# A change to a kernel

A Trainium2 kernel in raw Bass. Each change is traced through the code before it is run; then its result is given, and at the end why.

## The inputs

From the reference program:

~~~python
D_MODEL = 1024
BATCH = 1
SEQ = 512
DEPTH = 2
HEAD_DIM = 64
SWA_HEADS = 6
SWA_WIDTH = SWA_HEADS * HEAD_DIM
DILATED_BRANCHES = ((128, 1), (512, 4), (2048, 16))
SWA_BLOCK = 128
S5_CHANNELS = 256
S5_GROUP = 16
S5_GROUPS = S5_CHANNELS // S5_GROUP
S5_STATE = 64
S5_DT_MIN = 1e-3
S5_DT_MAX = 1e-1
MLA_HEADS = 6
MLA_NOPE = 64
MLA_ROPE = 32
MLA_QK = MLA_NOPE + MLA_ROPE
MLA_V = 64
MLA_WIDTH = MLA_HEADS * MLA_V
MLA_Q_LORA = 256
MLA_KV_LORA = 128
ROPE_THETA = 10000.0
ATTN_BLOCK = 128
D_MIX = SWA_WIDTH + S5_CHANNELS + MLA_WIDTH
IN_SPLITS = (SWA_WIDTH, SWA_WIDTH, SWA_WIDTH, S5_CHANNELS, MLA_Q_LORA, MLA_KV_LORA, MLA_ROPE)
IN_COLS = 3 * SWA_WIDTH + S5_CHANNELS + MLA_Q_LORA + MLA_KV_LORA + MLA_ROPE
T5_BUCKETS = 32
T5_MAX_DISTANCE = 2048
PEER_KEYS = 128
PEER_EXPERTS = PEER_KEYS * PEER_KEYS
PEER_HEADS = 8
PEER_TOPK = 16
PEER_DKEY = 256
PEER_BLOCK = 128
EPS = 1e-6
kernel_name = "hybrid_swa_s5_mla_peer_trunk"
~~~

The reference program's inputs, by name, type and shape:

~~~text
x: float32 [1, 512, 1024]
c: float32 [1, 1024]
w_in: float32 [2, 1024, 1824]
w_out: float32 [2, 1024, 1024]
mix_gain: float32 [2, 1024]
norm1_gain: float32 [2, 1024]
norm2_gain: float32 [2, 1024]
w_ada: float32 [2, 1024, 6144]
b_ada: float32 [2, 6144]
rel_bias: float32 [6, 32]
swa_q_gain: float32 [2, 64]
swa_k_gain: float32 [2, 64]
mla_q_lora_gain: float32 [2, 256]
mla_kv_lora_gain: float32 [2, 128]
w_uq: float32 [2, 256, 576]
w_ukv: float32 [2, 128, 768]
mla_q_gain: float32 [2, 96]
mla_k_gain: float32 [2, 96]
s5_a_re: float32 [2, 16, 64]
s5_a_im: float32 [2, 16, 64]
s5_b_re: float32 [2, 16, 64, 16]
s5_b_im: float32 [2, 16, 64, 16]
s5_c_re: float32 [2, 16, 16, 64]
s5_c_im: float32 [2, 16, 16, 64]
s5_d: float32 [2, 256]
s5_log_dt: float32 [2, 16]
w_glu: float32 [2, 256, 256]
b_glu: float32 [2, 256]
peer_wq: float32 [2, 1024, 2048]
peer_subkeys: float32 [2, 8, 2, 128, 128]
peer_u: float32 [2, 16384, 1024]
peer_v: float32 [2, 16384, 1024]
~~~

## The kernel

This version passes the check below. Parts that the changes do not touch are left out, as marked.

~~~python
import math
from contextlib import ExitStack
import numpy as np
import concourse.bass as bass
from concourse import mybir
ALU = mybir.AluOpType
ACT = mybir.ActivationFunctionType
AX = mybir.AxisListType
F32 = mybir.dt.float32
I32 = mybir.dt.int32
U32 = mybir.dt.uint32
P = 128
D = 1024
KD = D // P
S = 512
T = S // P
DEPTH = 2
TILES = DEPTH * T
# ... lines 19 to 22 left out
GROUPS = 16
STATE = 64
GC = 16
SJ = GROUPS * STATE // P
# ... lines 27 to 31 left out
KVLORA = 128
KEYS = 128
EXPERTS = KEYS * KEYS
# ... lines 35 to 42 stand in the diff
EPS = 1e-6
BUCKETS = 32
MAXDIST = 2048
# ... lines 46 to 49 left out
GELU_S = math.sqrt(0.044715)
GELU_T = math.sqrt(2.0 / math.pi)
ROUND = 1.5 * 2.0 ** 23
# ... lines 53 to 71 stand in the diff
                  / np.float32(math.log(MAXDIST / 16)) * np.float32(16)).astype(np.int32)
    bucket = np.where(dist < 16, dist, np.minimum(large, BUCKETS - 1))
    mult = sum(((dist >= 0) & (dist % dil == 0) & (dist <= window)).astype(np.float32)
               for window, dil in BRANCHES)
    rows = np.zeros((BUCKETS + 2, TOEP), np.float32)
    for b in range(BUCKETS):
        rows[b] = (bucket == b) & (dist >= 0)
    rows[BUCKETS] = np.where(mult > 0, np.log(np.maximum(mult, 1)), NEG)
# ... lines 80 to 85 left out
    pack = np.zeros((P, CPW), np.float32)
    pack[:, CP_EYE:CP_EYE + P] = np.eye(P)
    pack[::32, CP_SEL:CP_SEL + P] = 1.0
    pack[:, CP_COS:CP_COS + T * HALFR] = np.cos(ang).astype(np.float32).reshape(T, P, HALFR).transpose(1, 0, 2).reshape(P, -1)
    pack[:, CP_SIN:CP_SIN + T * HALFR] = np.sin(ang).astype(np.float32).reshape(T, P, HALFR).transpose(1, 0, 2).reshape(P, -1)
    means = [1 / HD] * 12 + [1 / QLORA, 1 / KVLORA, 1 / ROPE] + [1 / NOPE] * 6 + [1 / ROPE] * 6 + [1 / NOPE] * 6 + \
# ... lines 92 to 98 stand in the diff
    }
class Link:
    def __init__(self, eng, own):
        self.eng, self.own, self.count = eng, own, {}
    def mark(self, ins, sem=None):
        sem = sem or self.own
        n = self.count[sem.name] = self.count.get(sem.name, 0) + 1
        ins.then_inc(sem, 1)
        return n
    def __call__(self, ins, sem=None):
        n = self.mark(ins, sem)
        self.eng.wait_ge(sem or self.own, n)
class Feed:
    def __init__(self, work):
        self.work = work
        self.due = next(work, None)
    def upto(self, step):
        while self.due is not None and self.due <= step:
            self.due = next(self.work, None)
ADA_IN = {0: (0, 1, 2, 4, 3), 1: (5,), T - 1: (0, 1), T: (2, 4, 3), T + 1: (5,)}
# ... lines 119 to 134 stand in the diff
    order = []
    for j in range(TILES):
        ada = [("ada", l, 4 * r + c) for l, r in ada_rows(j) for c in range(4)]
        wi = [("wi", j, i) for i in range(8)]
        if j == 0:
            order += ada[:8] + wi + ada[8:9] + [("glu", j, 0), ("uk", j, 0)] + ada[9:18]
        else:
            order += wi + ada + [("glu", j, 0), ("uk", j, 0)]
        order += [("wo", j, i) for i in range(4)] + (ada[18:] if j == 0 else []) + [("wq", j, i) for i in range(8)]
    return order
def build(nc, a, out):
    outer = ExitStack()
    with outer:
        def sem(name):
            return outer.enter_context(nc.semaphore(name))
        top = FLOOR
        def place(name, shape, dt=F32, offset=None):
            nonlocal top
            size = -(-4 * math.prod(shape[1:]) // 32) * 32
            if offset is None:
                offset = top
                top += size
            assert offset + size <= CEILING, (name, offset, size)
            return nc.alloc_sbuf_tensor_at(name, shape, dt, offset=offset)
        ringbuf = place("ringbuf", [P, RING, 2 * D])
        MOD = place("MOD", [P, 4, D])
# ... lines 161 to 163 left out
        HT = place("HT", [P, KD, P])
        KTS = place("KTS", [P, 3, S])
        KTM = place("KTM", [QK, HEADS, S])
        VS = place("VS", [P, T, SWA])
        VM = place("VM", [P, T, SWA])
        BW = place("BW", [P, 2, 2, P])
# ... lines 170 to 184 stand in the diff
        MODC = place("MODC", [P, 2, 2, KD])
        MAG = place("MAG", [P, DEPTH, SJ])
        CAR = place("CAR", [P, 2, SJ])
        V0 = place("V0", [P, 24])
        RS = place("RS", [P, 24])
        NT = place("NT", [P, 24])
        VN = place("VN", [P, 2])
        RN = place("RN", [P, 2])
# ... lines 193 to 200 stand in the diff
        base = top
        ZB = [place(f"ZB{i}", [P, 4, P], offset=base + 2048 * i) for i in range(7)]
        YT, SQ5, G5, YB = (place(s, [P, 2, P], offset=base + 1024 * i) for i, s in enumerate(("YT", "SQ5", "G5", "YB")))
        PB = place("PB", [P, 2, S], offset=base)
        PT = place("PT", [P, 2, S], offset=base + 4096)
        BM = place("BM", [P, 2, S], offset=base + 8192)
        QTS = place("QTS", [P, 3, P], offset=base + 12288)
        SQ = place("SQ", [P, D], offset=base + 14336)
        QTM = place("QTM", [QK, HEADS, P], offset=base + 14336)
        CT = place("CT", [P, 3, P], offset=base + 18432)
        QM = place("QM", [P, HEADS, QK], offset=base + 19968)
        KC = place("KC", [P, HEADS, QK], offset=base + 22272)
        UT = place("UT", [P, 2, P], offset=base + 24576)
        PRJ = place("PRJ", [P, 1184], offset=base + 25600)
        R7 = place("R7", [P, 7, ROPE], offset=base + 30336)
        HM = place("HM", [P, D], offset=base + 31232)
        KR = place("KR", [P, 1, ROPE], offset=base + 35328)
# ... lines 218 to 244 stand in the diff
        xmid = nc.dram_tensor("xmid", (TILES, P, D), F32, kind="Internal").ap()
        xend = nc.dram_tensor("xend", (T, P, D), F32, kind="Internal").ap()
        dve_step, act_step, route_step = sem("dve_step"), sem("act_step"), sem("route_step")
        consts, bias_in, lp_in, s5b_in, gb_in = (sem(s) for s in ("consts", "bias_in", "lp_in", "s5b_in", "gb_in"))
        rel_in, bias_rows, bias_copied, bias_stored, skew_in, exp_c, cbc_in = (
            sem(s) for s in ("rel_in", "bias_rows", "bias_copied", "bias_stored", "skew_in", "exp_c", "cbc_in"))
        w_in = [sem(f"w_in{b}") for b in range(2 + FIRST)]
        sk_in = [sem(f"sk_in{b}") for b in range(2)]
# ... lines 253 to 259 stand in the diff
        u_ev, bu_mm, rotated, prod, y_mm, s5_y, s5_sq, s5_z, s5_th, s5_g, s5_gate, s5_yb = (
            sem(f"s5_{s}") for s in ("u_ev", "bu_mm", "rotated", "prod", "y_mm", "y", "sq", "z", "th", "g", "gate", "yb"))
        yb_tp, yb_ev, wi_ev = sem("yb_tp"), sem("yb_ev"), sem("wi_ev")
        sq_c, sq_q, at_rs, cn, cq_tp, ct_ev, swa_n, swa_tp, swa_ev, sq3, v_ev, prep_used, mla_n, mla_tp, mla_ev = (
            sem(f"at_{s}") for s in ("sq_c", "sq_q", "rs", "cn", "cq_tp", "ct_ev", "swa_n", "swa_tp", "swa_ev", "sq3",
                                     "v_ev", "prep_used", "mla_n", "mla_tp", "mla_ev"))
        lg, lmax, pexp, ptp, pev, omm, at_fin = (sem(f"at_{s}") for s in ("lg", "lmax", "pexp", "ptp", "pev", "omm", "fin"))
        mx_ss, mx_rs, mx_n, mx_tp, mx_ev, wo_res = (sem(f"mx_{s}") for s in ("ss", "rs", "n", "tp", "ev", "res"))
        n2_ss, n2_h, n2_tp, n2_ev = (sem(f"n2_{s}") for s in ("ss", "h", "tp", "ev"))
        q_mm, q_ev, s_ev, s_mm = sem("q_mm"), sem("q_ev"), sem("s_ev"), sem("s_mm")
        g_in, g_exp, idx_done = sem("g_in"), sem("g_exp"), sem("idx_done")
        dotted, squared, gated, diag_in, summed = (sem(f"v_{s}") for s in ("dotted", "squared", "gated", "diag_in", "summed"))
        sides_a, sides_d, folded, x_done = (sem(f"f_{s}") for s in ("sides_a", "sides_d", "folded", "x_done"))
        order = chunk_order()
        number = {c: n for n, c in enumerate(order)}
        ada_number = {c: m for m, c in enumerate(x for x in order if x[0] == "ada")}
        first = number[("wi", 1, 0)]
        slot, turn, before, held = [], [], [], {}
# ... lines 278 to 285 left out
        def ada_done(l, r):
            return ada_number[("ada", l, 4 * r + 3)] + 1
        def sp_program(sp):
            stores = {"xm": 0, "xf": 0}
            def chunk(c):
                kind, j, i = c
                n = number[c]
                if before[n] is not None:
# ... lines 294 to 300 stand in the diff
                    src, w = a["p_glu"][l], 2 * S5C
                elif kind == "uk":
                    src, w = a["p_uk"][l], UKW
                else:
                    src, w = a[f"p_{kind}"][l, :, i * CHUNK:(i + 1) * CHUNK], CHUNK
                sp.dma_start(weights(n)[:, 0:w], src).then_inc(w_in[slot[n]], 16)
            def keys(j, i):
                m = PH * j + i
                if m >= 2:
                    sp.wait_ge(s_mm, m - 1)
                sp.dma_start(SKT[:, m % 2, :], a["p_sk"][j // T, :, i * WIDE:(i + 1) * WIDE]).then_inc(sk_in[m % 2], 16)
            def load_s5(l):
                sp.dma_start(S5P[:, :, :].rearrange("p i j -> p (i j)"), a["p_s5a"][l]).then_inc(s5b_in, 16)
# ... lines 314 to 325 left out
            sp.dma_start(ccol[:, 0, :], a["c"].rearrange("a (k p) -> p (a k)", p=P),
                         allow_slow_non_contiguous=True).then_inc(consts, 16)
            sp.dma_start(CPK[:, :], a["c_pack"]).then_inc(consts, 16)
            sp.dma_start(sel[BUCKETS:BUCKETS + 2, :], a["c_sel"][BUCKETS:BUCKETS + 2, :]).then_inc(rel_in, 16)
            sp.dma_start(sel[0:BUCKETS, HEADS:HEADS + 1], a["c_sel"][0:BUCKETS, HEADS:HEADS + 1],
                         allow_slow_non_contiguous=True).then_inc(rel_in, 16)
            sp.dma_start(sel[0:BUCKETS, 0:HEADS], a["rel_bias"].rearrange("h b -> b h"),
# ... lines 333 to 338 stand in the diff
            load_s5(0)
            for i in range(2, 6):
                chunk(order[i])
# ... lines 342 to 352 left out
            for j in range(TILES):
                l, t = divmod(j, T)
                mine = order[number[("wi", j, 0)]:number[("wo", j, 2)]]
                if j == 0:
                    mine = order[16:24]
# ... lines 358 to 408 left out
                if j + 1 < TILES:
                    sp.wait_ge(xm_out, 16 * (j + 1))
                    if j + 1 < T:
                        src = a["x"][0, (j + 1) * P:(j + 2) * P, :]
                    else:
                        sp.wait_ge(xf_out, 16 * (j + 2 - T))
                        src = xend[j + 1 - T]
                    sp.dma_start(XM[:, :], src).then_inc(xm_in, 16)
            store_f(TILES - 2)
            load_f(TILES - 1)
            store_f(TILES - 1)
            sp.wait_ge(xf_out, 16 * TILES)
        def pool_program(pool):
# ... lines 422 to 429 stand in the diff
                if n >= RING:
                    pool.wait_ge(summed, n - RING + 1)
                pool.indirect_dma_start(
                    out=ring[n % RING], out_offset=None, in_=table,
                    in_offset=bass.IndirectOffsetOnAxis(ap=IDX[:, k % 2, s:s + 1], axis=0)).then_inc(ring_in[n % RING], 16)
        def pe_program(pe):
            def ada(chunks, step, bank=4):
                def combine(c):
                    m, r = ada_number[c], c[2] // 4
                    pe.wait_ge(ad_ev, m + 1)
                    if m >= 1:
                        pe.wait_ge(ad_out, m)
                    if r < 2:
                        for h in range(2):
                            last = pe.matmul(PS[:, bank + 1, 2 * h:2 * h + 2], ADP[:, h * P:(h + 1) * P], SEL[:, 0:2],
                                             start=True, stop=True)
                    else:
                        last = pe.matmul(PS[:, bank + 1, 0:WIDE], SEL, ADP[:, :], start=True, stop=True)
                    last.then_inc(ad_mm, 1)
                for i, c in enumerate(chunks):
                    yield step + i // 2
                    n, m = number[c], ada_number[c]
# ... lines 452 to 462 stand in the diff
                for h in range(2):
                    for c in range(2):
                        last = pe.transpose(PS[:, 6 + h, c * P:(c + 1) * P],
                                            BBS[:, c, 4 * h:4 * h + 4, :].rearrange("p j g -> p (j g)"), eye)
                    last.then_inc(bw_tp, 1)
            def tile(j):
# ... lines 469 to 472 left out
                pe.wait_ge(q_ev, PH * j) if j else pe.wait_ge(ad_out, 8)
# ... lines 474 to 480 left out
                pe.wait_ge(n1_ev, KD * (j + 1))
# ... lines 482 to 486 left out
                last.then_inc(w_done, 1)
# ... lines 488 to 494 left out
                if j >= 1:
                    pe.wait_ge(s_ev, PH * j)
# ... lines 497 to 506 left out
                for i in range(1, 8):
# ... lines 508 to 517 left out
                    last.then_inc(w_done, 1)
# ... lines 519 to 536 left out
                if more:
                    pe.wait_ge(ad_out, ada_number[more[-1]] + 1)
# ... lines 539 to 556 left out
                last.then_inc(w_done, 1)
# ... lines 558 to 571 left out
                last.then_inc(w_done, 1)
# ... lines 573 to 641 left out
                for i in range(4):
# ... lines 643 to 645 left out
                    if i == 0:
                        pe.wait_ge(bw_ev, 2 * (l + 2 if j == T - 1 else l + 1))
                        pe.wait_ge(mx_ev, KD * (j + 1))
# ... lines 649 to 654 left out
                    last.then_inc(w_done, 1)
# ... lines 656 to 665 left out
                def score(i):
                    m = PH * j + i
                    pe.wait_ge(q_ev, m + 1)
# ... lines 669 to 673 left out
                    last.then_inc(s_mm, 1)
                for i in range(PH):
# ... lines 676 to 678 left out
                    pe.wait_ge(q_ev, m - 1) if i >= 2 else pe.wait_ge(n2_ev, 2 * (j + 1))
# ... lines 680 to 684 left out
                    last.then_inc(w_done, 1)
# ... lines 686 to 689 left out
            def background():
# ... lines 691 to 696 left out
                pe.wait_ge(cbc_in, 1)
# ... lines 698 to 700 left out
            def pair(k, i):
# ... lines 702 to 707 left out
                for c in range(2):
                    for q in range(2):
                        row = ring[(n + q) % RING]
# ... lines 711 to 718 left out
            def fold_sides(k):
                pe.wait_ge(sides_a, k + 1)
                pe.wait_ge(sides_d, k + 1)
                pe.wait_ge(s_ev, PH * min(k + 2, TILES))
# ... lines 723 to 736 left out
            fold_sides(TILES - 1)
        def act_program(act):
            link = Link(act, act_step)
            def ada_ev(chunks, step, bank=4):
# ... lines 741 to 747 stand in the diff
                    if r == 4:
                        continue
                    act.wait_ge(ad_mm, m + 1)
                    if r < 2:
                        act.activation(MODC[:, l, r, 2 * at_:2 * at_ + 2], PS[:, bank + 1, 0:4:2], ACT.Copy).then_inc(ad_out, 1)
                    else:
                        act.activation(MOD[:, (2, 4, 3, 5).index(r), at_ * WIDE:(at_ + 1) * WIDE], PS[:, bank + 1, 0:WIDE],
                                       ACT.Copy).then_inc(ad_out, 1)
            def setup(l):
                dt, tmp, w, sn, s2 = (K5[:, i, :] for i in range(5))
                act.wait_ge(s5b_in, 64 * (l + 1))
                act.activation(dt, S5P[:, 2, :], ACT.Exp).then_inc(k_act, 1)
# ... lines 760 to 766 left out
                act.wait_ge(tab_f, l + 1)
                link(act.activation(CS[:, :, :], SN[:, :, :], ACT.Sin, scale=TWO_PI / 2))
                act.activation(SN[:, :, :], SN[:, :, :], ACT.Sin, scale=TWO_PI).then_inc(tab, 1)
# ... lines 770 to 777 stand in the diff
                    act.wait_ge(bw_tp, 2 * l + h + 1)
                    act.activation(BW[:, :, h, :], PS[:, 6 + h, 0:2 * P], ACT.Copy).then_inc(bw_ev, 1)
            def head(j, step):
                l = j // T
                if step == 0:
# ... lines 783 to 786 left out
                elif step == 1:
                    act.wait_ge(n1_rs, j + 1)
                    act.activation(HM[:, :], XM[:, :], ACT.Copy, scale=RN[:, 0:1]).then_inc(n1_h, 1)
                elif step == 2:
                    if j:
                        act.wait_ge(w_done, number[("wq", j - 1, 7)] + 1)
                    act.wait_ge(modc, l + 1)
# ... lines 794 to 798 left out
                elif step == 3:
                    act.wait_ge(w_done, number[("wi", j, 0)] + 1)
                    if j >= 2:
                        act.wait_ge(folded, j - 1)
                    act.activation(UT[:, :, :].rearrange("p h n -> p (h n)"), PS[:, 4, 0:WIDE], ACT.Copy).then_inc(u_ev, 1)
            def tile(j):
# ... lines 805 to 822 stand in the diff
                    bw_evac(0)
                    side = ada_ev([("ada", 0, 4 * r + c) for r in (2, 4, 3) for c in range(4)], 0, 0)
                    next(side)
                for i in range(1, 8):
                    yield at(j, 6 + i)
                    w = PIECES[i][1]
                    act.wait_ge(w_done, number[("wi", j, i)] + 1)
# ... lines 830 to 837 left out
                    act.activation(dst, PS[:, 4 + i % 2, 0:w], ACT.Copy).then_inc(wi_ev, 1)
# ... lines 839 to 859 left out
                for c, lo, hi in ((12, 768, 1024), (13, 1024, 1152)):
                    act.activation(PRJ[:, lo:hi], PRJ[:, lo:hi], ACT.Copy, scale=RS[:, c:c + 1]).then_inc(cn, 1)
# ... lines 862 to 873 left out
                act.wait_ge(w_done, number[("glu", j, 0)] + 1)
# ... lines 875 to 879 left out
                act.wait_ge(w_done, number[("uk", j, 0)] + 1)
                act.activation(VM[:, t, :], PS[:, 7, 0:384], ACT.Copy).then_inc(v_ev, 1)
                for bank, lo, w in ((4, 0, 384), (5, 384, 192), (6, 576, 384)):
                    act.activation(SQ[:, lo:lo + w], PS[:, bank, 0:w], ACT.Square).then_inc(sq3, 1)
                yield at(j, 17)
                act.wait_ge(yb_tp, j + 1)
                act.activation(HM[:, SWA:SWA + S5C], PS[:, 7, 0:WIDE], ACT.Copy, scale=0.25).then_inc(yb_ev, 1)
# ... lines 887 to 900 left out
                def evac(i):
# ... lines 902 to 905 left out
                    act.activation(PT[:, i % 2, 0:width], PS[:, 6, 0:width], ACT.Copy).then_inc(pev, 1)
# ... lines 907 to 925 left out
                for c, lo, hi in ((0, 0, SWA), (1, SWA, SWA + S5C), (2, SWA + S5C, D)):
                    act.activation(HM[:, lo:hi], HM[:, lo:hi], ACT.Copy, scale=RS[:, c:c + 1]).then_inc(mx_n, 1)
# ... lines 928 to 944 left out
                for b in range(2):
                    act.wait_ge(n2_tp, 2 * j + b + 1)
                    act.activation(HT[:, 4 * b:4 * b + 4, :].rearrange("p k n -> p (k n)"), PS[:, 4 + b, :],
                                   ACT.Copy).then_inc(n2_ev, 1)
                def score_ev(i):
# ... lines 950 to 970 stand in the diff
                next(first8)
                head(0, 0)
# ... lines 973 to 976 left out
                next(tables0)
                for _ in range(5):
# ... lines 979 to 989 stand in the diff
                for q in range(2):
                    th = link.mark(act.activation(TH[:, b, q:q + 1], SQY[:, b, q:q + 1], ACT.Tanh,
                                                  scale=Y[:, b, q:q + 1], bias=Y[:, b, q:q + 1]))
                act.wait_ge(gated, m + 1)
                act.wait_ge(act_step, th)
                for q in range(2):
                    w = link.mark(act.activation(W[:, b, q:q + 1], TH[:, b, q:q + 1], ACT.Identity,
# ... lines 997 to 1004 left out
            def sides(k):
                act.wait_ge(summed, SLOTS * (k + 1))
                act.activation(SIDES[:, 0, :, :], PS[:, 0:2, :], ACT.Copy).then_inc(sides_a, 1)
# ... lines 1008 to 1010 left out
            for k in range(TILES):
                feed.upto(PHASE[k] - 1)
                for i in range(PAIRS):
                    pair(k, i)
                    if k > 0 and i == 0:
                        sides(k - 1)
                    feed.upto(PHASE[k] + i)
# ... lines 1018 to 1024 stand in the diff
                link(dve.tensor_scalar(y.bitcast(I32), t.bitcast(I32), -1.0, float(0x5F3759DF), ALU.mult, ALU.add))
                for i in range(3):
                    link(dve.tensor_tensor(t, y, y, ALU.mult))
                    link(dve.scalar_tensor_tensor(t, t, -0.5, v, ALU.mult, ALU.mult))
                    last = dve.scalar_tensor_tensor(y, t, 1.5, y, ALU.add, ALU.mult)
                    if i < 2:
# ... lines 1031 to 1044 stand in the diff
                    dve.tensor_scalar(wr[:, half * 320:half * 320 + 320], PS[0:HEADS + 1, 2 + half, 0:320], -1.0, None,
                                      ALU.mult).then_inc(bias_copied, 1)
                norm1(0)
                for _ in setup(0):
                    pass
            def ada(chunks, step, bank=4):
                for i, c in enumerate(chunks):
                    m, l, r, at_ = ada_number[c], c[1], c[2] // 4, c[2] % 4
                    if r == 4:
                        yield step + i // 2
                        row = MOD[:, 1, at_ * WIDE:(at_ + 1) * WIDE]
                        dve.wait_ge(gb_in, 16 * (l + 1))
                        dve.wait_ge(ad_mm, m + 1)
# ... lines 1058 to 1060 left out
                    if (r, at_) == (1, 3):
                        yield step + i // 2
                        dve.wait_ge(ad_out, m + 1)
                        dve.scalar_tensor_tensor(MODC[:, l, 1, :], MODC[:, l, 1, :], 1.0, G1C[:, l, :],
                                                 ALU.add, ALU.mult).then_inc(modc, 1)
# ... lines 1066 to 1130 left out
            def tile(j):
# ... lines 1132 to 1200 left out
                dve.tensor_tensor(x, x, RS[:, 0:12].unsqueeze(2).to_broadcast([P, 12, HD]), ALU.mult).then_inc(swa_n, 1)
# ... lines 1202 to 1238 left out
                dve.tensor_copy(KC[:, :, NOPE:QK], KR[:, :, :].to_broadcast([P, HEADS, ROPE])).then_inc(mla_n, 1)
# ... lines 1240 to 1275 left out
                for i in range(4):
                    yield at(j, 36 + i)
                    cols = slice(i * WIDE, (i + 1) * WIDE)
                    dve.wait_ge(w_done, number[("wo", j, i)] + 1)
                    if i == 0:
                        dve.wait_ge(ad_out, ada_done(l, 2))
# ... lines 1282 to 1290 left out
                dve.wait_ge(ad_out, ada_done(l, 3))
                dve.wait_ge(wo_res, 4 * (j + 1))
                link(dve.scalar_tensor_tensor(h2, XM[:, :], RN[:, 1:2], MOD[:, 1, :], ALU.mult, ALU.mult))
                dve.tensor_tensor(h2, h2, MOD[:, 2, :], ALU.add).then_inc(n2_h, 1)
                yield from route(j)
# ... lines 1296 to 1302 stand in the diff
                    ins.then_inc(route_step, 1)
                early = j + 1 < TILES
                def next_norm():
                    nonlocal early
                    if early and now >= at(j + 1, 1):
                        early = False
                        norm1(j + 1)
                def top16(values, tops, places):
                    for half in range(2):
                        part = slice(8 * half, 8 * half + 8)
                        step(dve.max(tops[:, part], values))
                        dve.wait_ge(route_step, routed)
                        step(dve.max_index(places[:, part], tops[:, part], values))
                        if half == 0:
# ... lines 1317 to 1369 stand in the diff
                    for side in range(2):
                        top16(SC[:, 2 * h + side, :], T1[:, 2 * h + side, :], I1[:, 2 * h + side, :])
                        now += 0.65
                        yield now
                        next_norm()
                    dve.wait_ge(route_step, routed)
                    step(dve.tensor_tensor(CA[:, :, :], T1[:, 2 * h, :].unsqueeze(2).to_broadcast([P, TOPK, TOPK]),
# ... lines 1377 to 1387 stand in the diff
                    next_norm()
            def background():
                yield at(0, 0)
                once()
                yield from ada([("ada", 0, i) for i in range(8)], at(0, 0))
                for j in range(TILES):
# ... lines 1394 to 1400 stand in the diff
                    row = ring[n % RING][:, 0:D]
                    dve.scalar_tensor_tensor(row, row, GELU_T, H2[:, k % 2, :], ALU.mult, ALU.mult,
                                             accum_out=Y[:, b, q:q + 1]).then_inc(dotted, 1)
                dve.wait_ge(dotted, 2 * m + 2)
                dve.tensor_tensor(G[:, b, :], Y[:, b, :], GATE[:, k % 2, 2 * i:2 * i + 2], ALU.mult).then_inc(gated, 1)
            def sides(k):
                dve.wait_ge(summed, SLOTS * (k + 1))
                dve.tensor_copy(SIDES[:, 1, :, :], PS[:, 2:4, :]).then_inc(sides_d, 1)
            def finish(k):
                dve.wait_ge(folded, k + 1)
                dve.wait_ge(xf_in, 16 * (k + 1))
                dve.wait_ge(ad_out, ada_done(k // T, 5))
# ... lines 1413 to 1444 left out
                dve_program(dve)
def kernel(**inputs):
    import numpy as _np
# ... lines 1448 to 1454 stand in the diff
    wi = v["w_in"]
    laid = {"x": v["x"], "c": v["c"], "rel_bias": v["rel_bias"], "norm2_gain": v["norm2_gain"]}
    laid["p_wi"] = _np.concatenate([rows(wi[:, :, lo:lo + w], w) for lo, w in PIECES], axis=2)
    laid["p_wo"] = _np.concatenate([rows(v["w_out"][:, :, i * WIDE:(i + 1) * WIDE], WIDE) for i in range(4)], axis=2)
    laid["p_wq"] = _np.concatenate([rows(v["peer_wq"][:, :, i * WIDE:(i + 1) * WIDE], WIDE) for i in range(8)], axis=2)
    laid["p_sk"] = v["peer_subkeys"].transpose(0, 4, 1, 2, 3).reshape(DEPTH, P, PH * 2 * KEYS)
    uq = v["w_uq"].reshape(DEPTH, QLORA, HEADS, QK)
    uq = _np.concatenate([uq[:, :, :, :NOPE].reshape(DEPTH, QLORA, -1), uq[:, :, :, NOPE:].reshape(DEPTH, QLORA, -1)], axis=2)
# ... lines 1463 to 1472 stand in the diff
    none = _np.zeros((DEPTH, P - QK), _np.float32)
    def state(w):
        return w.reshape(DEPTH, SJ, 2, STATE, -1).transpose(0, 2, 3, 1, 4).reshape(DEPTH, P, SJ, -1)
    gq, gk = v["mla_q_gain"], v["mla_k_gain"]
    rope = _np.concatenate([_np.tile(gq[:, NOPE:], (1, HEADS)), gk[:, NOPE:]], axis=1)
    ldt = _np.broadcast_to(v["s5_log_dt"][:, :, None], (DEPTH, GROUPS, STATE))
    laid["p_s5a"] = _np.concatenate([state(v["s5_a_re"])[:, :, :, 0], state(v["s5_a_im"])[:, :, :, 0],
                                     state(ldt)[:, :, :, 0]], axis=2)
    laid["p_g1"] = v["norm1_gain"].reshape(DEPTH * KD, P).T
    laid["p_lp"] = _np.concatenate([
        cols(v["mix_gain"], 8),
        _np.tile(v["swa_q_gain"], (1, 2))[:, :, None], _np.tile(v["swa_k_gain"], (1, 2))[:, :, None],
# ... lines 1485 to 1495 left out
    laid["p_s5c"] = _np.concatenate([blocks(v["s5_c_re"].transpose(0, 1, 3, 2)), blocks(v["s5_c_im"].transpose(0, 1, 3, 2))],
                                    axis=2)
# ... lines 1498 to 1508 left out
~~~

## The check

Each version is built for the chip and then run in the instruction-level simulator with its race detector on. The run must end, and the outputs must be finite and agree with the reference within bounds. A version can fail by a data race, a semaphore race, a deadlock, NaN or inf, wrong values, a read of memory that it has not written, or a refusal by the build. The simulator fills memory that was never written with NaN and refuses most reads of bytes that still belong to an earlier tile.

## Change 1, to the kernel above

~~~diff
--- before.py
+++ after.py
@@ -35,8 +35,11 @@
 PH = 8
 TOPK = 16
 SLOTS = PH * TOPK
+BATCH = 2
+BATCHES = PH // BATCH
+LOT = SLOTS // BATCHES
 PAIRS = SLOTS // 2
-RING = 8
+RING = 10
 FIRST = 4
 DIAGS = 4
 HALF = P // 2
@@ -53,19 +56,20 @@
 ROUND13 = 1.5 * 2.0 ** 10
 TWO_PI = 6.283185
 TOEP = 640
-FLOOR = 16512
+SCRATCH = 2048
+FLOOR = SCRATCH + 128
 CEILING = 229344
 WIDE = 256
 CHUNK = KD * WIDE
-ADA_W = CHUNK + WIDE
+ADA_ROWS = DEPTH * 24
 PIECES = ((768 + 384, 256), (768 + 640, 256), (768 + 896, 160), (0, 256), (256, 256), (512, 256), (768, 192), (960, 192))
 WI_AT = [sum(KD * w for _, w in PIECES[:i]) for i in range(len(PIECES) + 1)]
 UKW = 2 * HEADS * QK + HEADS * (NOPE + HD)
 LP_MIX, LP_SQ, LP_SK, LP_MQ, LP_MK, LP_QL, LP_KV, LP_D, LP_BG, LP_ROPE = (
     0, 8, 9, 10, 11, 12, 14, 15, 17, 19)
 LPW = LP_ROPE + 7 * ROPE
-CP_EYE, CP_SEL, CP_COS, CP_SIN, CP_MEANS, CP_LIST, CP_E0 = 0, 128, 256, 320, 384, 424, 440
-CPW = 441
+CP_EYE, CP_SEL, CP_COS, CP_SIN, CP_MEANS, CP_LIST = 0, 128, 256, 320, 384, 424
+CPW = 440
 def constants():
     dist = S - 1 - np.arange(TOEP)
     large = 16 + (np.log(np.maximum(dist, 1).astype(np.float32) / np.float32(16))
@@ -92,7 +96,6 @@
         [1 / SWA, 1 / S5C, 1 / SWA]
     pack[:, CP_MEANS:CP_MEANS + len(means)] = np.array(means, np.float32)
     pack[:, CP_LIST:CP_LIST + TOPK] = np.arange(TOPK)
-    pack[0, CP_E0] = 1.0
     return {
         "c_rows": rows, "c_sel": sel, "c_pack": pack,
         "c_steps": np.broadcast_to(np.arange(1, P + 1, dtype=np.float32), (P, P)).copy(),
@@ -119,16 +122,27 @@
 def shift(j):
     return 2 * len(ADA_IN.get(j, ())) if j > 0 else 0
 def clocks():
-    start, phase = [-PAIRS], [0]
+    start, phase = [-LEAD], [0]
     for j in range(1, TILES + 1):
-        start.append(max(phase[j - 1], start[j - 1] + shift(j - 1) + TAIL - 3))
+        start.append(max(phase[j - 1], start[j - 1] + shift(j - 1) + TAIL - 5))
         phase.append(max(phase[j - 1] + PAIRS, start[j] + shift(j) + READY) if j < TILES else None)
     return start, phase
-READY = 56
+LEAD = 58
+READY = 54
 TAIL = 65
 START, PHASE = clocks()
 def at(j, step):
     return START[j] + step + (shift(j) if step >= 14 else 0)
+def route_clock(j):
+    heads, batches, now = [], [], at(j, 43)
+    for h in range(PH):
+        now = max(now, at(j, 43.5 + 1.5 * h))
+        heads.append(now)
+        now += 2.0
+        if h % BATCH == BATCH - 1:
+            batches.append(now)
+            now += 1.4
+    return heads, batches
 def ada_rows(j):
     return [(0 if j < T - 1 else 1, r) for r in ADA_IN.get(j, ())]
 def chunk_order():
@@ -170,15 +184,16 @@
         CW = place("CW", [P, 2, SJ, 32])
         SN = place("SN", [P, SJ, P])
         CS = place("CS", [P, SJ, P])
-        WB = place("WB", [P, 2, ADA_W])
+        WB = place("WB", [P, 2, CHUNK])
         SKT = place("SKT", [P, 2, 2 * P])
         DIAG = place("DIAG", [P, DIAGS, HALF])
         fold = place("fold", [P, HALF])
         CPK = place("CPK", [P, CPW])
-        CBC = place("CBC", [P, KD + 1, 32])
+        CBC = place("CBC", [P, KD, 32])
         LP = place("LP", [P, LPW])
         LQ = place("LQ", [P, 4])
         ADP = place("ADP", [P, WIDE])
+        ADB = place("ADB", [ADA_ROWS, WIDE])
         IDX = place("IDX", [P, 2, SLOTS], U32)
         GATE = place("GATE", [P, 2, SLOTS])
         G1C = place("G1C", [P, DEPTH, KD])
@@ -193,8 +208,8 @@
         NMX = place("NMX", [P, 4])
         DEN = place("DEN", [P, 2 * HEADS])
         RDN = place("RDN", [P, 2 * HEADS])
-        Y, SQY, TH, G, W = (place(f"v_{s}", [P, 4, 2]) for s in ("y", "sq", "th", "g", "w"))
-        SU = place("SU", [P, PH // 2])
+        Y, SQY, TH, G, W = (place(f"v_{s}", [P, RING // 2, 2]) for s in ("y", "sq", "th", "g", "w"))
+        SU = place("SU", [P, BATCH])
         eye = CPK[:, CP_EYE:CP_EYE + P]
         SEL = CPK[:, CP_SEL:CP_SEL + P]
         ring = [ringbuf[:, b, :] for b in range(RING)]
@@ -218,27 +233,27 @@
         BRI = place("BRI", [P, 2, SJ, 32], offset=base + 18432)
         BBS = place("BBS", [P, 2, SJ, 32], offset=base + 20480)
         BT = place("BT", [P, SJ, 32], offset=base + 22528)
-        S5P = place("S5P", [P, 3, SJ], offset=base + 36608)
+        S5P = place("S5P", [P, 3, SJ], offset=base + 36416)
         STP = place("STP", [P, P], offset=base + 35456)
-        K5 = place("K5", [P, 20, SJ], offset=base + 35968)
+        K5 = place("K5", [P, 14, SJ], offset=base + 35968)
         SC = place("SC", [P, 2 * PH, KEYS], offset=base)
         T1 = place("T1", [P, 2 * PH, TOPK], offset=base + 8192)
         I1 = place("I1", [P, 2 * PH, TOPK], U32, offset=base + 9216)
         I1f = place("I1f", [P, 2 * PH, TOPK], offset=base + 10240)
         B1 = place("B1", [P, PH, TOPK], offset=base + 11264)
         BC = place("BC", [P, PH, TOPK], U32, offset=base + 11776)
-        EQ = place("EQ", [P, SLOTS // 2, TOPK], offset=base + 12288)
+        EQ = place("EQ", [P, LOT, TOPK], offset=base + 12288)
         CA = place("CA", [P, TOPK, TOPK], offset=base + 16384)
-        B2 = place("B2", [P, 2, SLOTS // 2], U32, offset=base + 17408)
-        B2f = place("B2f", [P, 2, SLOTS // 2], offset=base + 17920)
-        EX = place("EX", [P, 2, SLOTS // 2], offset=base + 18432)
+        B2 = place("B2", [P, 2, LOT], U32, offset=base + 17408)
+        B2f = place("B2f", [P, 2, LOT], offset=base + 17920)
+        EX = place("EX", [P, 2, LOT], offset=base + 18432)
         QP = place("QP", [P, 2, WIDE], offset=base + 18944)
         SIDES = place("SIDES", [P, 2, 2, S], offset=base + 18944)
         rows = nc.alloc_sbuf_tensor_at("rows", [BUCKETS + 2, TOEP], F32, offset=FLOOR + 0)
         sel = nc.alloc_sbuf_tensor_at("sel", [BUCKETS + 2, HEADS + 1], F32, offset=FLOOR + 2560)
         wr = nc.alloc_sbuf_tensor_at("wr", [HEADS + 1, TOEP], F32, offset=FLOOR + 3136)
         ccol = nc.alloc_sbuf_tensor_at("ccol", [P, 3, KD], F32, offset=FLOOR + 5696)
-        WF = nc.alloc_sbuf_tensor_at("WF", [P, FIRST, ADA_W], F32, offset=FLOOR + 24576)
+        WF = nc.alloc_sbuf_tensor_at("WF", [P, FIRST, CHUNK], F32, offset=FLOOR + 24576)
         PS = outer.enter_context(nc.psum_tensor("PS", [P, 8, 512], F32))
         toep = nc.dram_tensor("toep", (HEADS + 1, TOEP), F32, kind="Internal").ap()
         skew = nc.dram_tensor("skew", (HEADS + 1, P, TOEP + 1), F32, kind="Internal").ap()
@@ -253,7 +268,7 @@
         bm_in = [sem(f"bm_in{b}") for b in range(2)]
         ring_in = [sem(f"ring_in{b}") for b in range(RING)]
         w_done = sem("w_done")
-        ad_ev, ad_mm, ad_out, modc = sem("ad_ev"), sem("ad_mm"), sem("ad_out"), sem("modc")
+        ad_dot, ad_ev, ad_mm, ad_out, modc = (sem(s) for s in ("ad_dot", "ad_ev", "ad_mm", "ad_out", "modc"))
         k_act, k_dve, bw_tp, bw_ev, tab_f, tab = (sem(f"s5_{s}") for s in ("k_act", "k_dve", "bw_tp", "bw_ev", "tab_f", "tab"))
         xm_in, xm_out, xf_in, xf_out = (sem(s) for s in ("xm_in", "xm_out", "xf_in", "xf_out"))
         n1_ss, n1_rs, n1_h, n1_tp, n1_ev = (sem(f"n1_{s}") for s in ("ss", "rs", "h", "tp", "ev"))
@@ -294,7 +309,7 @@
                     sp.wait_ge(w_done, before[n] + 1)
                 l = j // T
                 if kind == "ada":
-                    src, w = a["p_ada"][j, :, i * ADA_W:(i + 1) * ADA_W], ADA_W
+                    src, w = a["p_ada"][j, :, i * CHUNK:(i + 1) * CHUNK], CHUNK
                 elif kind == "wi":
                     src, w = a["p_wi"][l, :, WI_AT[i]:WI_AT[i + 1]], WI_AT[i + 1] - WI_AT[i]
                 elif kind == "glu":
@@ -333,6 +348,7 @@
                          allow_slow_non_contiguous=True).then_inc(rel_in, 16)
             sp.dma_start(rows[:, :], a["c_rows"]).then_inc(bias_in, 16)
             sp.dma_start(G1C[:, :, :].rearrange("p l k -> p (l k)"), a["p_g1"]).then_inc(consts, 16)
+            sp.dma_start(ADB[:, :], a["p_bada"]).then_inc(consts, 16)
             chunk(order[0])
             chunk(order[1])
             sp.dma_start(XM[:, :], a["x"][0, 0:P, :]).then_inc(xm_in, 16)
@@ -422,8 +438,8 @@
             table = a["p_uv"]
             for n in range(TILES * SLOTS):
                 k, s = divmod(n, SLOTS)
-                if s % (SLOTS // 2) == 0:
-                    pool.wait_ge(idx_done, 2 * k + 1 + s // (SLOTS // 2))
+                if s % LOT == 0:
+                    pool.wait_ge(idx_done, BATCHES * k + 1 + s // LOT)
                 if n == 0:
                     pool.wait_ge(w_done, first)
                     pool.wait_ge(bias_stored, 16)
@@ -452,11 +468,14 @@
                     pe.wait_ge(w_in[slot[n]], turn[n])
                     if i >= 1:
                         pe.wait_ge(ad_ev, m)
-                    for k in range(KD + 1):
+                    row = 24 * c[1] + c[2]
+                    for k in range(KD):
                         g = 32 * (k % 4)
                         last = pe.matmul(PS[g:g + 32, bank, 0:WIDE], CBC[:, k, :], weights(n)[:, k * WIDE:(k + 1) * WIDE],
-                                         start=(k < 4), stop=(k >= 5), skip_group_check=True)
+                                         start=(k < 4), stop=(5 <= k), skip_group_check=True)
                     last.then_inc(w_done, 1)
+                    pe.matmul(PS[0:32, bank, 0:WIDE], eye[0:ADA_ROWS, row:row + 1].to_broadcast([ADA_ROWS, 32]),
+                              ADB[:, :], start=False, stop=True, skip_group_check=True).then_inc(ad_dot, 1)
                     combine(c)
             def setup(l):
                 pe.wait_ge(k_dve, 3 * (l + 1))
@@ -741,7 +760,7 @@
                 for i, c in enumerate(chunks):
                     yield step + i // 2
                     m, l, r, at_ = ada_number[c], c[1], c[2] // 4, c[2] % 4
-                    act.wait_ge(w_done, number[c] + 1)
+                    act.wait_ge(ad_dot, m + 1)
                     if m >= 1:
                         act.wait_ge(ad_mm, m)
                     act.activation(ADP[:, :], PS[:, bank, 0:WIDE], ACT.Copy).then_inc(ad_ev, 1)
@@ -770,8 +789,8 @@
                 link(act.activation(CS[:, :, :], CS[:, :, :], ACT.Square, scale=math.sqrt(2.0)))
                 act.activation(CS[:, :, :], CS[:, :, :], ACT.Copy, scale=-1.0, bias=1.0).then_inc(tab, 1)
             def gates(j, g):
-                act.wait_ge(g_in, 2 * j + g + 1)
-                gate = GATE[:, j % 2, g * SLOTS // 2:(g + 1) * SLOTS // 2]
+                act.wait_ge(g_in, BATCHES * j + g + 1)
+                gate = GATE[:, j % 2, g * LOT:(g + 1) * LOT]
                 act.activation(gate, gate, ACT.Exp).then_inc(g_exp, 1)
             def bw_evac(l):
                 for h in range(2):
@@ -805,18 +824,19 @@
                 l, t = divmod(j, T)
                 kcols = slice(t * P, (t + 1) * P)
                 owed = j > 0
+                last = route_clock(j - 1)[1][-1] + 0.5 if j else None
                 for step in range(2 if j == 0 else 0, 4):
-                    if owed and at(j - 1, TAIL - 1) <= at(j, step):
+                    if owed and last <= at(j, step):
                         owed = False
-                        yield at(j - 1, TAIL - 1)
-                        gates(j - 1, 1)
+                        yield last
+                        gates(j - 1, BATCHES - 1)
                     yield at(j, step)
                     if j == 0 and step == 3:
                         next(tables0, None)
                     head(j, step)
                 if owed:
-                    yield at(j - 1, TAIL - 1)
-                    gates(j - 1, 1)
+                    yield last
+                    gates(j - 1, BATCHES - 1)
                 side = None
                 if j == 0:
                     yield at(j, 4)
@@ -950,21 +970,26 @@
                     act.wait_ge(s_mm, PH * j + i + 1)
                     act.activation(SC[:, 2 * i:2 * i + 2, :].rearrange("p h n -> p (h n)"), PS[:, 6 + i % 2, 0:WIDE],
                                    ACT.Copy).then_inc(s_ev, 1)
-                for i in range(PH):
+                due = [(b + 0.5, g) for g, b in enumerate(route_clock(j)[1][:-1])]
+                for i in range(PH + 1):
+                    while due and due[0][0] <= at(j, 42 + 1.5 * i):
+                        b, g = due.pop(0)
+                        yield b
+                        gates(j, g)
                     yield at(j, 42 + 1.5 * i)
-                    act.wait_ge(w_done, number[("wq", j, i)] + 1)
-                    if i >= 2:
-                        act.wait_ge(s_mm, PH * j + i - 1)
-                    act.activation(QP[:, i % 2, :], PS[:, 4 + i % 2, 0:WIDE], ACT.Copy).then_inc(q_ev, 1)
+                    if i < PH:
+                        act.wait_ge(w_done, number[("wq", j, i)] + 1)
+                        if i >= 2:
+                            act.wait_ge(s_mm, PH * j + i - 1)
+                        act.activation(QP[:, i % 2, :], PS[:, 4 + i % 2, 0:WIDE], ACT.Copy).then_inc(q_ev, 1)
                     if i >= 1:
                         score_ev(i - 1)
-                yield at(j, 42 + 1.5 * PH)
-                score_ev(PH - 1)
-                yield at(j, READY - 3)
-                gates(j, 0)
+                for b, g in due:
+                    yield b
+                    gates(j, g)
             def background():
                 yield at(0, 0)
-                act.wait_ge(consts, 48)
+                act.wait_ge(consts, 64)
                 act.activation(ccol[:, 1, :], ccol[:, 0, :], ACT.Exp, scale=-1.0).then_inc(exp_c, 1)
                 first8 = ada_ev([("ada", 0, i) for i in range(8)], at(0, 0))
                 next(first8)
@@ -979,11 +1004,11 @@
                     next(first8, None)
                 for j in range(TILES):
                     yield from tile(j)
-                yield at(TILES - 1, TAIL - 1)
-                gates(TILES - 1, 1)
+                yield route_clock(TILES - 1)[1][-1] + 0.5
+                gates(TILES - 1, BATCHES - 1)
             def pair(k, i):
                 m = PAIRS * k + i
-                b = m % 4
+                b = m % (RING // 2)
                 act.wait_ge(dotted, 2 * m + 2)
                 act.activation(SQY[:, b, :], Y[:, b, :], ACT.Square, scale=GELU_S / GELU_T).then_inc(squared, 1)
                 act.wait_ge(squared, m + 1)
@@ -1018,7 +1043,7 @@
             sides(TILES - 1)
         def dve_program(dve):
             link = Link(dve, dve_step)
-            routed = 0
+            routed = batched = 0
             def rsqrt(v, y, n):
                 t = NT[:, 0:n]
                 link(dve.tensor_scalar(t.bitcast(I32), v.bitcast(I32), 1, None, ALU.logical_shift_right))
@@ -1031,14 +1056,12 @@
                         link(last)
                 return last
             def once():
-                dve.wait_ge(consts, 48)
+                dve.wait_ge(consts, 64)
                 dve.wait_ge(exp_c, 1)
                 link(dve.tensor_scalar(ccol[:, 1, :], ccol[:, 1, :], 1.0, None, ALU.add))
                 link(dve.reciprocal(ccol[:, 2, :], ccol[:, 1, :]))
                 link(dve.tensor_tensor(ccol[:, 0, :], ccol[:, 0, :], ccol[:, 2, :], ALU.mult))
-                link(dve.tensor_copy(CBC[:, 0:KD, :], ccol[:, 0, :].unsqueeze(2).to_broadcast([P, KD, 32])))
-                dve.tensor_copy(CBC[:, KD, :], CPK[:, CP_E0:CP_E0 + 1].to_broadcast([P, 32])).then_inc(cbc_in, 1)
-                dve.wait_ge(cbc_in, 1)
+                dve.tensor_copy(CBC[:, :, :], ccol[:, 0, :].unsqueeze(2).to_broadcast([P, KD, 32])).then_inc(cbc_in, 1)
                 link(dve.tensor_tensor(fold[:, :], eye[:, 0:HALF], eye[:, HALF:P], ALU.add))
                 for half in range(2):
                     dve.wait_ge(bias_rows, half + 1)
@@ -1296,7 +1319,8 @@
             def route(j):
                 nonlocal routed
                 l = j // T
-                now = at(j, 43)
+                heads, batches = route_clock(j)
+                now = heads[0]
                 def step(ins):
                     nonlocal routed
                     routed += 1
@@ -1317,53 +1341,50 @@
                             dve.wait_ge(route_step, routed)
                             step(dve.match_replace(values, tops[:, part], values, LOWEST))
                             dve.wait_ge(route_step, routed)
-                def group(g):
-                    nonlocal now
-                    heads = slice(4 * g, 4 * g + 4)
-                    gate = GATE[:, j % 2, g * SLOTS // 2:(g + 1) * SLOTS // 2].rearrange("p (h s) -> p h s", s=TOPK)
+                def batch(g):
+                    nonlocal now, batched
+                    mine = slice(BATCH * g, BATCH * (g + 1))
+                    gate = GATE[:, j % 2, g * LOT:(g + 1) * LOT].rearrange("p (h s) -> p h s", s=TOPK)
                     dve.wait_ge(route_step, routed)
-                    dve.tensor_tensor(gate, B1[:, heads, :], B1[:, heads, 0:1].to_broadcast([P, 4, TOPK]),
+                    dve.tensor_tensor(gate, B1[:, mine, :], B1[:, mine, 0:1].to_broadcast([P, BATCH, TOPK]),
                                       ALU.subtract).then_inc(g_in, 1)
-                    bc = BC[:, heads, :].rearrange("p h s -> p (h s)")
-                    step(dve.tensor_copy(I1f[:, 8 * g:8 * g + 8, :], I1[:, 8 * g:8 * g + 8, :]))
+                    bc = BC[:, mine, :].rearrange("p h s -> p (h s)")
+                    both = slice(2 * BATCH * g, 2 * BATCH * (g + 1))
+                    step(dve.tensor_copy(I1f[:, both, :], I1[:, both, :]))
                     step(dve.tensor_scalar(B2[:, 0, :], bc, 4, None, ALU.logical_shift_right))
                     step(dve.tensor_scalar(B2[:, 1, :], bc, 15, None, ALU.bitwise_and))
                     dve.wait_ge(route_step, routed)
                     step(dve.tensor_copy(B2f[:, :, :], B2[:, :, :]))
-                    yield now
-                    next_norm()
-                    i4 = I1f[:, 8 * g:8 * g + 8, :].rearrange("p (h j) k -> p h j k", j=2)
-                    eq4 = EQ[:, :, :].rearrange("p (h s) k -> p h s k", h=4)
+                    i4 = I1f[:, both, :].rearrange("p (h j) k -> p h j k", j=2)
+                    eq4 = EQ[:, :, :].rearrange("p (h s) k -> p h s k", h=BATCH)
                     lst = CPK[:, CP_LIST:CP_LIST + TOPK]
                     for i in range(2):
-                        now += 1.3
+                        now += 0.7
                         yield now
                         next_norm()
                         dve.wait_ge(route_step, routed)
-                        step(dve.tensor_tensor(EQ[:, :, :], B2f[:, i, :].unsqueeze(2).to_broadcast([P, SLOTS // 2, TOPK]),
-                                               lst.unsqueeze(1).to_broadcast([P, SLOTS // 2, TOPK]), ALU.is_equal))
+                        step(dve.tensor_tensor(EQ[:, :, :], B2f[:, i, :].unsqueeze(2).to_broadcast([P, LOT, TOPK]),
+                                               lst.unsqueeze(1).to_broadcast([P, LOT, TOPK]), ALU.is_equal))
                         dve.wait_ge(route_step, routed)
-                        step(dve.tensor_tensor(eq4, eq4, i4[:, :, i, :].unsqueeze(2).to_broadcast([P, 4, TOPK, TOPK]),
+                        step(dve.tensor_tensor(eq4, eq4, i4[:, :, i, :].unsqueeze(2).to_broadcast([P, BATCH, TOPK, TOPK]),
                                                ALU.mult))
                         dve.wait_ge(route_step, routed)
                         step(dve.tensor_reduce(EX[:, i, :], EQ[:, :, :], AX.X, ALU.add))
                     dve.wait_ge(route_step, routed)
                     step(dve.scalar_tensor_tensor(EX[:, 0, :], EX[:, 0, :], float(KEYS), EX[:, 1, :], ALU.mult, ALU.add))
                     dve.wait_ge(route_step, routed)
-                    dve.tensor_scalar(IDX[:, j % 2, g * SLOTS // 2:(g + 1) * SLOTS // 2], EX[:, 0, :],
-                                      float(l * EXPERTS), None, ALU.add).then_inc(idx_done, 1)
-                    now = max(now, at(j, READY - 2 if g == 0 else TAIL))
-                    yield now
-                    next_norm()
-                    dve.wait_ge(g_exp, 2 * j + g + 1)
+                    dve.tensor_scalar(IDX[:, j % 2, g * LOT:(g + 1) * LOT], EX[:, 0, :], float(l * EXPERTS), None,
+                                      ALU.add).then_inc(idx_done, 1)
+                    dve.wait_ge(g_exp, BATCHES * j + g + 1)
                     step(dve.tensor_reduce(SU[:, :], gate, AX.X, ALU.add))
                     dve.wait_ge(route_step, routed)
                     step(dve.reciprocal(SU[:, :], SU[:, :]))
                     dve.wait_ge(route_step, routed)
                     step(dve.scalar_tensor_tensor(gate, gate, 0.5 / GELU_T,
-                                                  SU[:, :].unsqueeze(2).to_broadcast([P, 4, TOPK]), ALU.mult, ALU.mult))
+                                                  SU[:, :].unsqueeze(2).to_broadcast([P, BATCH, TOPK]), ALU.mult, ALU.mult))
+                    batched += 1
                 for h in range(PH):
-                    now = max(now, at(j, 43.5 + 1.5 * h))
+                    now = heads[h]
                     yield now
                     next_norm()
                     dve.wait_ge(s_ev, PH * j + h + 1)
@@ -1377,11 +1398,11 @@
                                            T1[:, 2 * h + 1, :].unsqueeze(1).to_broadcast([P, TOPK, TOPK]), ALU.add))
                     dve.wait_ge(route_step, routed)
                     top16(CA[:, :, :].rearrange("p a b -> p (a b)"), B1[:, h, :], BC[:, h, :])
-                    now += 0.7
-                    if h == 3:
-                        yield from group(0)
-                    if h == PH - 1:
-                        yield from group(1)
+                    if h % BATCH == BATCH - 1:
+                        now = batches[h // BATCH]
+                        yield now
+                        next_norm()
+                        yield from batch(h // BATCH)
                 if early:
                     now = max(now, at(j + 1, 1))
                     yield now
@@ -1394,7 +1415,8 @@
                     yield from tile(j)
             def pair(k, i):
                 m = PAIRS * k + i
-                b = m % 4
+                b = m % (RING // 2)
+                assert batched > (2 * m + 1) // LOT
                 for q in range(2):
                     n = 2 * m + q
                     dve.wait_ge(ring_in[n % RING], 16 * (n // RING + 1))
@@ -1448,7 +1470,7 @@
     import concourse.bacc as _bacc
     from concourse import mybir as _mybir
     from concourse.bass_utils import run_bass_kernel_spmd as _run
-    nc = _bacc.Bacc("TRN2", target_bir_lowering=False, num_devices=1)
+    nc = _bacc.Bacc("TRN2", target_bir_lowering=False, num_devices=1, dynamic_dma_scratch_size=SCRATCH)
     v = {n: _np.asarray(x) for n, x in inputs.items()}
     def rows(w, cols):
         return _np.asarray(w).reshape(DEPTH, -1, P, cols).transpose(0, 2, 1, 3).reshape(DEPTH, P, -1)
@@ -1463,10 +1485,8 @@
     ukv = v["w_ukv"].reshape(DEPTH, KVLORA, HEADS, 2, NOPE).transpose(0, 1, 3, 2, 4).reshape(DEPTH, KVLORA, -1)
     laid["p_uk"] = _np.concatenate([rows(uq, HEADS * QK), ukv], axis=2)
     laid["p_glu"] = rows(v["w_glu"], S5C)
-    ada = [_np.concatenate([rows(v["w_ada"][:, :, i * WIDE:(i + 1) * WIDE], WIDE),
-                            _np.broadcast_to(v["b_ada"][:, None, i * WIDE:(i + 1) * WIDE], (DEPTH, P, WIDE))], axis=2)
-           for i in range(24)]
-    laid["p_ada"] = _np.concatenate(ada, axis=2)
+    laid["p_ada"] = _np.concatenate([rows(v["w_ada"][:, :, i * WIDE:(i + 1) * WIDE], WIDE) for i in range(24)], axis=2)
+    laid["p_bada"] = v["b_ada"].reshape(ADA_ROWS, WIDE)
     def cols(w, n):
         return w.reshape(DEPTH, n, P).transpose(0, 2, 1)
     one = _np.ones((DEPTH, ROPE), _np.float32)
~~~

### Trace

1. Hunks in order.
   - Constants: `BATCH = 2`, `BATCHES = 4`, `LOT = 32`, `RING` 8 to 10, `FLOOR` 16512 to 2176, adaLN chunk width 2304 to 2048, `CP_E0` removed.
   - Clock: `LEAD = 58`, `READY = 54`, `TAIL - 5`, new `route_clock`.
   - SBUF: `WB`, `WF`, `CBC` shrink; `ADB` is new; `Y..W` get 5 slots; `SU` is [P, 2]; `K5` has 14 rows; `S5P` moves; `EQ`, `B2`, `B2f`, `EX` halve.
   - Semaphores: `ad_dot` is new, `ring_in` becomes 10, `consts` gets a fourth DMA.
   - SP: shorter chunk source, `ADB` load. Pool: `idx_done` every 32 slots.
   - PE: 8 matmuls plus a bias matmul. ACT: waits `ad_dot`, four `gates`. DVE: `once`, `batch`, an assert in `pair`.
   - Host: scratch size 2048, `p_bada`.

2. Space. `FLOOR` 2176 + ring 81920 = 84096; `MOD` 100480. Lines 161 to 163 are left out; if they hold `XM`, `H2` (two tiles) and one more [P, D] buffer, 16384 gives 116864. `HT` 120960, `KTS` 127104, `KTM` 139392, `VS` and `VM` 151680, `BW` and `CW` 155776, `SN` and `CS` 163968, `WB` 180352, `SKT` 182400, `DIAG` and `fold` 183680, `CPK` 185440, `CBC` 186464, `LP` 187456, `LQ` 187488, `ADP` and `ADB` 189536, `IDX` and `GATE` 191584. The small buffers add 1184, so base = 192768. The overlay ends with `S5P` at 36416 + 96 = 36512, total 229280 against `CEILING` 229344. It fits by 64 bytes on that assumption. Independently of it, the base grows 16384 - 14336 - 2048 - 128 + 1024 + 160 - 32 = 1024 bytes, and the overlay loses 192.

3. Does `K5` still hold its users? The printed user takes `range(5)`. `K5` ends at 35968 + 448 = 36416, exactly where `S5P` starts, and `STP` ends at 35968. The DVE setup lines are left out, so an index of 14 or more cannot be checked.

4. Early aliases. `WF` spans `FLOOR` + 24576 to + 57344, inside the 81920-byte ring. `rows`, `sel`, `wr` and `ccol` also lie there. Pool's first gather still waits `w_done` at `first` and `bias_stored`. The old floor was 16384 + 128 and the new one is 2048 + 128, so the scratch and `ringbuf` do not overlap.

5. Scratch capacity. Each gather moves 128 rows, and at most ten ring slots are outstanding. With one descriptor per row, an engine gets 8 plus a completion. 2048 bytes of 16-byte descriptors is 128, against 90 for ten gathers. The Trainium skill (debugging hangs) names overflow of the carveout as a hang cause; this count stays below it, though how rows of 8192 bytes are split is not printed. A residual risk remains.

6. Bias matmul. The stationary operand is `eye[0:48, row:row+1]` broadcast to [48, 32], the moving one `ADB` [48, 256]; both start at partition 0, and the output is `PS[0:32, bank]`. It yields `ADB[row]` on 32 partitions. `b_ada` reshaped to (48, 256) puts chunk i of layer l in row 24l + i, and `row = 24 * c[1] + c[2]` matches for (0, 0) = 0 and (1, 23) = 47. Is the sum kept? k = 0 starts quadrant 0, k = 4 adds there, and the bias has `start=False`, so it adds too. `SEL` has ones at rows 0, 32, 64 and 96, so the bias counts once.

7. Could ACT read the bank before the bias lands? It now waits `ad_dot` at m + 1, which rides on the bias matmul itself. The Trainium skill (tensor engine page) says matmuls complete in program order, so the other quadrants are covered. `combine` runs for every ada chunk in order, so `ad_dot` counts match `ada_number`. The earlier `w_done` frees only weight bytes, which the bias does not read.

8. `ADB` before its first read. `consts` is raised by `ccol`, `CPK`, `G1C` and `ADB`: 64. ACT and DVE wait for 64. PE waits `cbc_in`, raised after DVE's wait. `CBC` is now one copy carrying that increment. The removed DVE wait protected nothing that the next `fold` add reads. PE's lines 691 to 696 are left out.

9. Ring slots. Pair m uses rows 2m and 2m + 1 modulo 10 and scratch slot m % 5. Reusing `Y[:, b]` at m + 5 needs `ring_in` for row 2m + 10, which Pool issues after `summed` reaches 2m + 1; the second row needs 2m + 2. That sum needs `W` of pair m, so the slot's old readers have finished. The `DIAG` reuse wait is left out; `DIAGS` is unchanged.

10. Clock by hand. Shifts are 0, 2, 0, 4, 6, 2, 0, 0. Starts: -58, 2, 64, 128, 192, 258, 320, 384. Phases: 0, 64, ..., 448. Relative to the shifted start, batches come at 47.5, 52.9, 58.3 and 63.7, each with its last section 1.4 later. Tile 0: -10.5, -5.1, 0.3, 5.7. The assert needs counts 1, 2, 3, 4 at pairs 0, 16, 32, 48; the last is done near 7.1. Tile 5 finishes at 325.1, before pair time 368. The assert holds.

11. Can `g_exp` deadlock? ACT gates come at b + 0.5 and DVE waits at b + 1.4. Batch 0 at 48.0 versus 48.9: ACT acts after pair 48, DVE blocks after pair 49 if its left-out loop matches ACT's. The others pair as 54/55, 59/60, 65/66. Whatever ACT needs from DVE is already issued. Gate 0 needs heads 0 and 1, so scores 0 and 1, evacuated at 43.5 + 1.5 = 45 at the latest. Gate 1 needs score 3, evacuated at i = 4. The final gate of tile 0 falls at 6.2, after ACT head step 3 of tile 1 at 5; for tile 2 it is at 128.2, before step 1 at 129. Both orders leave DVE's waits satisfied.

12. ACT head step 1 of tile 1 (time 3) waits `n1_rs`, and DVE may reach `norm1(1)` only at 3.7, after pair 4. Pair 4 needs rows 8 and 9, free from the start; in general pair i + 1 needs pair i - 4 summed, which ACT has already passed. No cycle.

13. `batch` data. B2 to B2f, EQ twice, EX and IDX each sit behind `wait_ge(route_step, routed)`. Shapes: `gate` [P, 2, 16], `i4` [P, 2, 2, 16], `EQ` [P, 32, 16], `SU` [P, 2]. The last `gate` write has no wait of its own before `pair` reads it. Is that stale? `pair` waits `dotted` at 2m + 2, raised by later DVE instructions on a strict FIFO queue, so the write is complete.

14. Overlays and idle buffers. `EX` ends at 18688, below `QP` and `SIDES` at 18944. ACT's `sides(k - 1)` comes at phase k, after tile k's last score at 54 (tile 4: 252 against 256). `GATE` and `IDX` of tile j were last used by tile j - 2, whose pairs end before batch 0 (tile 2: 111.5 against 64). Pool waits `4k + 1 + s // 32`, matching four increments a tile.

15. Weighing. No printed line gives a fault. The riskiest new access is the bias matmul into a bank ACT reads, closed by `act.wait_ge(ad_dot, m + 1)`. The left-out users of `K5` and the small DMA scratch remain the chief uncertainties. The forecast is that the version passes.

Verdict before the run: it passes the check (chance of passing: 80 in 100).

### Result

The version passed the check. It also gave the right result on a Trainium2 chip.

## Why change 1 passed

A near version failed with a data race:

~~~text
RaceCondition: Single-core race (core 0)
WRITE(SIDES_136) without proper synchronization with prior op READ(QP_135) which is PE instruction #4615, but this WRITE is only synchronized with PE instructions through #4613.
Prior Instruction I-10797 :  PE Matmult out=[dt.float32@PS_set+3712:[[4096, 128], [1, 128]]] in=[dt.float32@SKT_64_set+384:[[512, 128], [1, 128]], dt.float32@QP_135_set+384:[[512, 128], [1, 128]]] start_tensor_calc=True stop_tensor_calc=True tile_size=(128, 128) tile_position=(0, 0)  update:S[s_mm]++1
[cut]
~~~

From that version to this one:

~~~diff
--- before.py
+++ after.py
@@ -125,5 +125,5 @@
     start, phase = [-LEAD], [0]
     for j in range(1, TILES + 1):
-        start.append(max(phase[j - 1], start[j - 1] + shift(j - 1) + TAIL - 3))
+        start.append(max(phase[j - 1], start[j - 1] + shift(j - 1) + TAIL - 5))
         phase.append(max(phase[j - 1] + PAIRS, start[j] + shift(j) + READY) if j < TILES else None)
     return start, phase
~~~

It could most easily break where `SIDES` and `QP` share `base + 18944`. ACT's `sides(k - 1)` writes `SIDES[:, 0, :, :]`, which covers all 2048 bytes of `QP`. Its only wait is `summed`, which covers tile k's score matmuls only if PE issues them before the pair matmul that raises the awaited count. `act.wait_ge(s_mm, PH * j + i + 1)` in `score_ev` covers them too, if ACT issues `score_ev(7)` first. ACT runs `feed.upto(PHASE[k] - 1)`, then pair 0, then `sides(k - 1)`, so the score must fall due by `PHASE[k] - 1`.

With `TAIL - 5`, tile 4 starts at 192. Its last score is at 192 + 6 + 54 = 252, and the cutoff is 255. Tile 5 gives 314 against 319.

With `TAIL - 3`, tile 4 starts at 196, so the score is at 256, the same as `PHASE[4]`. Tile 5 starts at 264 and ties at 320. In both, `sides` is issued before the wait. The message names that pair: `WRITE(SIDES_136)` against a PE read of `QP_135+384`, output at 3712 = 7 × 512 + 128, column 128 of bank 7, with `s_mm` raised. That is an odd score, by the clock number 7 and likely of tile 4; the message does not name the tile. The deciding rule comes from the code's issue order and the message.

The trace in hindsight. The forecast was right. Step 14 decided it: it compared tile 4's last score with `sides`, "252 against 256", and both numbers recount. One time in step 12 is off: head 6 of tile 0 starts at 1.7 and yields at 2.35 and 3.0, each followed by `next_norm()`, so DVE reaches `norm1(1)` at 3.0, which equals `at(1, 1)`, and not at 3.7; the step's conclusion does not depend on it. It did not say that the cutoff is 255, nor name the waits on which the order rests. Step 15 ranked the bias matmul as the riskiest access; the near run shows that the overlay order was the thin one. Step 2 rested on left-out buffers, step 3 on left-out `K5` users and step 5 on a guessed descriptor count. The pass settles the fit in space and shows no fault from `K5` in the simulator; the correct chip run shows the 2048-byte scratch sufficed there.

To carry over. When a change moves a hand-made issue clock, recompute for each tile whether the instruction carrying the protecting wait still falls due before the write that reuses an overlaid buffer, using the loop's real cutoff (`PHASE[k] - 1` here) and treating a tie as too late.
